# A change to a kernel

A Trainium2 kernel in Tile. Each change is traced through the code before it is run; then its result is given, and at the end why.

## The inputs

From the reference program:

~~~python
D_MODEL = 1024
BATCH = 1
SEQ = 256
DEPTH = 2
HEAD_DIM = 64
RET_HEADS = 4
FOX_HEADS = 4
RWKV_HEADS = 4
RET_W = RET_HEADS * HEAD_DIM
FOX_W = FOX_HEADS * HEAD_DIM
RWKV_W = RWKV_HEADS * HEAD_DIM
RET_CHUNK = 128
FOX_BLOCK = 128
ROPE_BASE = 10000.0
DECAY_LORA = 64
AAA_LORA = 64
GATE_LORA = 128
N_BRANCH = 3
D_FF = -(-(8 * D_MODEL) // (3 * 256)) * 256
NORM_EPS = 1e-6
RET_GN_EPS = 1e-5
RWKV_GN_EPS = 64e-5
RET_COLS = 4 * RET_W
FOX_COLS = 3 * FOX_W + FOX_HEADS
RWKV_COLS = 3 * RWKV_W + DECAY_LORA + AAA_LORA + GATE_LORA
GATE_COLS = N_BRANCH * D_MODEL
IN_COLS = RET_COLS + FOX_COLS + RWKV_COLS + GATE_COLS
kernel_name = "hybrid_retention_fox_rwkv7_gated_block"
_drawn_inputs = setup_inputs
def setup_inputs(seed: int = 0) -> dict:
    key = jax.random.key(seed)
    ks = jax.random.split(key, 32)
    f32 = jnp.float32
    nrm = lambda k, shape, s: (jax.random.normal(k, shape, f32) * s)
    L, D = DEPTH, D_MODEL
    return {
        "x": nrm(ks[0], (BATCH, SEQ, D), 1.0),
        "mix_norm": 1.0 + nrm(ks[1], (L, D), 0.02),
        "w_in": nrm(ks[2], (L, D, IN_COLS), D ** -0.5),
        "ret_gn": 1.0 + nrm(ks[3], (L, RET_W), 0.02),
        "fox_q_norm": 1.0 + nrm(ks[4], (L, HEAD_DIM), 0.02),
        "fox_k_norm": 1.0 + nrm(ks[5], (L, HEAD_DIM), 0.02),
        "fox_f_bias": 2.0 + nrm(ks[6], (L, FOX_HEADS), 0.5),
        "rwkv_mu": jax.random.uniform(ks[7], (L, RWKV_COLS), f32),
        "rwkv_w0": nrm(ks[8], (L, RWKV_W), 0.5),
        "rwkv_w2": nrm(ks[9], (L, DECAY_LORA, RWKV_W), 0.1),
        "rwkv_a0": nrm(ks[10], (L, RWKV_W), 0.1),
        "rwkv_a2": nrm(ks[11], (L, AAA_LORA, RWKV_W), 0.1),
        "rwkv_g2": nrm(ks[12], (L, GATE_LORA, RWKV_W), GATE_LORA ** -0.5),
        "rwkv_k_k": 0.85 + nrm(ks[13], (L, RWKV_W), 0.02),
        "rwkv_k_a": 1.0 + nrm(ks[14], (L, RWKV_W), 0.02),
        "rwkv_r_k": nrm(ks[15], (L, RWKV_W), 0.1),
        "rwkv_gn": 1.0 + nrm(ks[16], (L, RWKV_W), 0.02),
        "p_ret": nrm(ks[17], (L, RET_W, D), RET_W ** -0.5),
        "p_fox": nrm(ks[18], (L, FOX_W, D), FOX_W ** -0.5),
        "p_rwkv": nrm(ks[19], (L, RWKV_W, D), RWKV_W ** -0.5),
        "w_out": nrm(ks[20], (L, D, D), D ** -0.5),
        "ffn_norm": 1.0 + nrm(ks[21], (L, D), 0.02),
        "w_gate_up": nrm(ks[22], (L, D, 2 * D_FF), D ** -0.5),
        "w_down": nrm(ks[23], (L, D_FF, D), D_FF ** -0.5),
    }
def setup_inputs(seed=0):
    import zlib
    import numpy as np
    out = dict(_drawn_inputs(seed))
    spreads = {}
    factors = {'ret_gn': 6.434,
     'fox_q_norm': 8.0,
     'fox_k_norm': 8.0,
     'rwkv_k_k': 64.0,
     'rwkv_k_a': 5.611,
     'rwkv_gn': 6.255,
     'ffn_norm': 4.565}
    for name, (base, spread) in spreads.items():
        noise = np.random.default_rng([zlib.crc32(name.encode()), seed]).standard_normal(out[name].shape)
        drawn = base * np.exp(spread * noise) if base else spread * noise
        out[name] = __import__('jax').numpy.asarray(drawn.astype(out[name].dtype))
    for name, factor in factors.items():
        out[name] = (out[name] * factor).astype(out[name].dtype)
    return out
~~~

## The kernel

This version passes the check below. Parts that the changes do not touch are left out, as marked.

~~~python
from contextlib import ExitStack
import numpy as np
import concourse.bass as bass
import concourse.tile as tile
from concourse import mybir
F32 = mybir.dt.float32
F32R = mybir.dt.float32r
AF = mybir.ActivationFunctionType
ALU = mybir.AluOpType
AX = mybir.AxisListType
P = 128
T = 256
DM = 1024
KT = DM // P
DEPTH = 2
HD = 64
DFF = 2816
FT = DFF // P
C = 32
NC = T // C
NEG = 1e30
HALF_EXP = -0.5 * float(np.exp(-0.5))
def _consts():
    p = np.arange(P)
    f = np.float32
    d = {}
    d["ident"] = np.eye(P, dtype=f)
    d["bones"] = (p[:, None] // HD == p[None, :] // HD).astype(f)
    d["sel"] = (p[:, None] // HD == np.arange(2)[None, :]).astype(f)
    t = np.arange(T)
    d["tri"] = np.stack([(p[:, None] + P * s) <= t[None, :] for s in range(2)], 1).astype(f)
    half = HD // 2
    inv = (10000.0 ** (-np.arange(half, dtype=f) / half)).astype(f)
    ang = (t.astype(f)[None, :] * inv[p % half][:, None]).astype(f)
    d["cos"] = np.cos(ang).astype(f)
    d["sin"] = (np.sin(ang) * np.where(p % HD < half, -1.0, 1.0)[:, None]).astype(f)
    lg = np.log1p(-np.exp2(-5.0 - np.arange(4, dtype=np.float64)))
    dist = t[None, None, :] - p[:, None, None]
    m = np.where(dist >= 0, np.exp(lg[None, :, None] * np.maximum(dist, 0)), 0.0) * HD ** -0.5
    d["retmask"] = m.astype(f)
    causal = np.where(p[None, :] <= p[:, None], 0.0, NEG)
    d["foxmask"] = np.concatenate([np.zeros((P, P)), causal], 1).astype(f)
    d["tinit"] = ((p[:, None, None] // 32) * 8 + np.arange(8)[None, :, None] == np.arange(C)[None, None, :]).astype(f)
    d["smask"] = np.broadcast_to((np.arange(2 * T) % C != 0).astype(f), (P, 2 * T))
    s = p % C
    tt = np.arange(C)
    d["gmask"] = np.concatenate([s[:, None] <= tt[None, :], s[:, None] < tt[None, :]], 1).astype(f)
    krow = (p // C) % 2 == 1
    d["keye"] = ((s[:, None] == tt[None, :]) & krow[:, None]).astype(f)
    d["vrow"] = (krow[:, None] / 64.0).astype(f)
    cols = [1e-6, 1e-6 * 0.5, 1e-5 * 0.5, 64e-5 * 0.5, 1.0, 10 * np.log(2.0), 0.0]
    d["cc"] = np.broadcast_to(np.array(cols, f)[None, :], (P, len(cols)))
    return {k: np.ascontiguousarray(v.reshape(P, -1), dtype=f) for k, v in d.items()}
CONSTS = _consts()
C_SHAPE = {"tri": (2, T), "retmask": (4, T), "tinit": (8, C), "smask": (2, T)}
FETCHED = ("retmask", "cos", "sin", "tinit", "smask")
C_ORDER = [k for k in CONSTS if k not in FETCHED] + list(FETCHED)
C_OFF = {}
_o = 0
for _k in C_ORDER:
    C_OFF[_k] = (_o, CONSTS[_k].shape[1])
    _o += CONSTS[_k].shape[1]
    if _k == C_ORDER[-len(FETCHED) - 1]:
        C_RES = _o
C_TOT = _o
PARAMS = [("mixg", 8), ("ffng", 8), ("mu", 8), ("w0", 2), ("a0", 2), ("kk", 2), ("ka", 2), ("rk", 2),
          ("rgn", 2), ("retgn", 2), ("fq", 1), ("fk", 1), ("fb", 4), ("w2a2", 256), ("g2", 256)]
P_OFF = {}
# ... lines 69 to 72 left out
P_TOT = _o
P_RES = P_OFF["w2a2"][0]
N_IN = 9
def pack_inputs(inp, depth=DEPTH):
    f = {k: np.asarray(v) for k, v in inp.items()}
    out = {}
    def fm(a, n):
        return a.reshape(n, P).T
# ... lines 81 to 83 left out
    for l in range(depth):
        fb = np.broadcast_to(f["fox_f_bias"][l][None, :], (P, 4))
        cols = {
# ... lines 87 to 90 left out
            "fq": np.tile(f["fox_q_norm"][l], 2)[:, None], "fk": np.tile(f["fox_k_norm"][l], 2)[:, None],
            "fb": fb, "w2a2": np.concatenate([f["rwkv_w2"][l], f["rwkv_a2"][l]], 0), "g2": f["rwkv_g2"][l],
        }
        pr.append(np.concatenate([cols[k] for k, _ in PARAMS], 1))
    out["par"] = np.ascontiguousarray(np.stack(pr))
    def tiles(w, cols, nk):
        return w[:, cols].reshape(nk, P, -1, P).transpose(1, 2, 0, 3)
    R, F, W, G = 0, 1024, 1024 + 772, 1024 + 772 + 1024
# ... lines 99 to 113 left out
    pp, wo, wg, wd = [], [], [], []
# ... lines 115 to 127 left out
class Kernel:
    def __init__(self, ctx, tc, d, depth=DEPTH, debug=None):
# ... lines 130 to 133 left out
        self.cp = e(tc.tile_pool(name="cp", bufs=1))
        self.raw = e(tc.tile_pool(name="raw", bufs=2))
        self.spl = e(tc.tile_pool(name="spl", bufs=4))
        self.xp = e(tc.tile_pool(name="xp", bufs=4))
        self.ps = e(tc.tile_pool(name="ps", bufs=4, space=bass.MemoryType.PSUM))
        self.dr = e(tc.tile_pool(name="dr", bufs=1, space=bass.MemoryType.DRAM))
        self.uid = 0
        self.xt = []
        for j in range(4):
            t = self.xp.tile([P, 2, T], F32, tag="x", bufs=5, name=f"x0_{j}")
            nc.sync.dma_start(t, d["xt"][:, 2 * j:2 * j + 2, :])
            self.xt.append(t)
        self.par = []
        for l in range(depth):
            t = self.cp.tile([P, P_RES], F32, name=f"par{l}")
            nc.sync.dma_start(t, d["par"][l, :, 0:P_RES])
            self.par.append(t)
        con = self.cp.tile([P, C_RES], F32, name="con")
# ... lines 152 to 162 left out
    def dc(self, k):
        o, n = C_OFF[k]
        v = self.d["const"][:, o:o + n]
        return v.rearrange("p (a b) -> p a b", a=C_SHAPE[k][0]) if k in C_SHAPE else v
    def prm(self, l, k, i=0, n=1):
        o, w = P_OFF[k]
        return self.par[l][:, o + i:o + i + n]
    def nm(self, s):
        self.uid += 1
        return f"{s}_{self.uid}"
    def blocks(self, src, n, width=P, per=8):
        nc = self.nc
        raw = self.raw.tile([P, 2080], F32, tag="raw", name=self.nm("raw"))
        nc.sync.dma_start(raw[:, :n * width], src)
        got = []
        for s in range(0, n, per):
            m = min(per, n - s)
            r = raw[:, s * width:(s + m) * width]
            hi = self.spl.tile([P, 1040], F32R, tag="whi", name=self.nm("whi"))
            lo = self.spl.tile([P, 1040], F32R, tag="wlo", name=self.nm("wlo"))
# ... lines 183 to 187 left out
    def mm3(self, out, w, x, first, last):
        nc = self.nc
        (wh, wl), (xh, xl) = w, x
        nc.tensor.matmul(out, wh, xh, start=first, stop=False)
        nc.tensor.matmul(out, wh, xl, start=False, stop=False)
        nc.tensor.matmul(out, wl, xh, start=False, stop=last)
    def gemm_pair(self, src, xs):
        ps = self.ps.tile([P, 2, T], F32, tag="mm", name=self.nm("mm"))
        n = len(xs)
        w = []
        for o in range(0, 2 * n, 16):
            m = min(16, 2 * n - o)
            w += self.blocks(src[:, o * P:(o + m) * P], m)
        for m in range(2):
            for k in range(n):
                self.mm3(ps[:, m, :], w[m * n + k], xs[k], k == 0, k == n - 1)
        return ps
    def rsqrt(self, pool, tag, ss, scale, eps_half, shape, bufs=None):
        nc = self.nc
        z = pool.tile(shape, F32, tag=tag, bufs=bufs, name=self.nm("z"))
        y = pool.tile(shape, F32, tag=tag, bufs=bufs, name=self.nm("y"))
        u = pool.tile(shape, F32, tag=tag, bufs=bufs, name=self.nm("u"))
        nc.vector.tensor_scalar(out=z, in0=ss, scalar1=0.5 * scale, scalar2=eps_half, op0=ALU.mult, op1=ALU.add)
        nc.scalar.activation(y, z, AF.Ln, scale=2.0)
        nc.scalar.activation(y, y, AF.Exp, scale=-0.5)
        nc.scalar.activation(u, y, AF.Square)
        nc.vector.scalar_tensor_tensor(out=u, in0=u, scalar=-1.0, in1=z, op0=ALU.mult, op1=ALU.mult)
        nc.vector.scalar_tensor_tensor(out=y, in0=u, scalar=1.5, in1=y, op0=ALU.add, op1=ALU.mult)
        return y
    def split(self, pool, src, shape, tags, scale=None):
        nc = self.nc
        hi = pool.tile(shape, F32R, tag=tags[0], name=self.nm("hi"))
        lo = pool.tile(shape, F32R, tag=tags[1], name=self.nm("lo"))
        hf = hi.bitcast(F32)
        if scale is None:
            nc.scalar.copy(hi, src)
            nc.vector.tensor_tensor(out=lo, in0=src, in1=hf, op=ALU.subtract)
        else:
            nc.scalar.activation(hi, src, AF.Copy, scale=scale)
            nc.vector.scalar_tensor_tensor(out=lo, in0=src, scalar=scale, in1=hf, op0=ALU.mult, op1=ALU.subtract)
        return hi, lo
    def norm(self, l, gname, natural):
        nc = self.nc
        xs = []
        acc = self.xp.tile([P, 2, T], F32, tag="acc", bufs=1, name=self.nm("acc"))
        for j in range(4):
            x = self.xt[j]
            hi = self.xp.tile([P, 2, T], F32R, tag="xh", name=self.nm("xh"))
            lo = self.xp.tile([P, 2, T], F32R, tag="xl", name=self.nm("xl"))
# ... lines 237 to 244 left out
            else:
                sq = self.xp.tile([P, 2, T], F32, tag="sq", bufs=1, name=self.nm("sq"))
                nc.scalar.activation(sq, x, AF.Square)
                nc.vector.tensor_tensor(out=acc, in0=acc, in1=sq, op=ALU.add)
        tot = self.xp.tile([P, T], F32, tag="tot", bufs=1, name=self.nm("tot"))
        nc.vector.tensor_tensor(out=tot, in0=acc[:, 0, :], in1=acc[:, 1, :], op=ALU.add)
        pss = self.ps.tile([P, T], F32, tag="mm", name=self.nm("pss"))
        nc.tensor.matmul(pss, self.c["tri"][:, 0, P:], tot, start=True, stop=True)
        rstd = self.rsqrt(self.xp, "rs", pss, 1.0 / DM, 0.5e-6, [P, T], 3)
        rn = None
        if natural:
            pn = self.ps.tile([P, 2], F32, tag="mm", name=self.nm("pn"))
            for t in range(2):
                nc.tensor.matmul(pn[:, t:t + 1], tot[:, t * P:(t + 1) * P], self.c["tri"][:, 0, P:P + 1], start=True, stop=True)
            rn = self.rsqrt(self.xp, "rn", pn, 1.0 / DM, 0.5e-6, [P, 2])
        return xs, rstd, rn
    def mm3n(self, out, x, w, s, first, last):
        nc = self.nc
        (wh, wl), (xh, xl) = w, x
        nc.tensor.matmul(out, xh[:, s], wh, start=first, stop=False)
        nc.tensor.matmul(out, xh[:, s], wl, start=False, stop=False)
        nc.tensor.matmul(out, xl[:, s], wh, start=False, stop=last)
    def win(self, l, j, xs):
        return self.gemm_pair(self.d["win"][l, j], xs)
    def gemm_v(self, src, width, xs):
        ps = [self.ps.tile([P, width], F32, tag="mm", name=self.nm("mv")) for _ in range(2)]
        w = self.blocks(src, KT, width=width, per=4)
        for k in range(KT):
            for t in range(2):
                self.mm3n(ps[t], xs[k], w[k], slice(t * P, (t + 1) * P), k == 0, k == KT - 1)
        return ps
    def b2(self, ap):
        return ap.unsqueeze(1).broadcast_to([P, 2, T])
    def layer(self, l):
        tc, nc, d = self.tc, self.nc, self.d
        xs, rstd, rn = self.norm(l, "mixg", True)
        with ExitStack() as st:
            e = st.enter_context
            self.big = e(tc.tile_pool(name="big", bufs=1))
            self.t2 = e(tc.tile_pool(name="t2", bufs=13))
            self.sm = e(tc.tile_pool(name="sm", bufs=1))
            self.mixers(l, xs, rstd, rn)
            mx = []
            for j in range(4):
                ps = self.ps.tile([P, 2, T], F32, tag="mm", name=self.nm("pt"))
# ... lines 290 to 295 left out
            for j in range(4):
                ps = self.gemm_pair(d["wo"][l, j], mx)
                x = self.xp.tile([P, 2, T], F32, tag="x", bufs=5, name=self.nm("x"))
# ... lines 299 to 305 left out
        rw = self.rwkv_in(l, xs, rstd)
# ... lines 307 to 309 left out
        def step(n):
            try:
                clock[n] += next(run[n])
            except StopIteration:
                del run[n], clock[n]
            for m, g in self.start:
                run[m], clock[m] = g, clock["gemm"]
            self.start = []
# ... lines 318 to 322 left out
    def gemms(self, l, xs, rstd, rn):
# ... lines 324 to 326 left out
        for _ in self.fox_in(l, xs, rstd, rn, fx):
# ... lines 328 to 330 left out
        for _ in self.ret_in(l, xs, rstd, rn, rt):
# ... lines 332 to 334 left out
        sc = self.sm.tile([P, 2], F32, name="gsc")
        nc.vector.tensor_scalar(out=sc, in0=rn, scalar1=0.5, scalar2=None, op0=ALU.mult)
        gates = {}
        for b in (0, 1, 2):
            for c in range(2):
                ps = [self.ps.tile([P, 512], F32, tag="mm", name=self.nm("mg")) for _ in range(2)]
# ... lines 341 to 346 left out
                for t in range(2):
                    g = self.big.tile([P, 512], F32, tag="gate", bufs=8, name=self.nm("gate"))
# ... lines 349 to 352 left out
            for bb in ((0, 1) if b == 1 else (2,)):
# ... lines 354 to 358 left out
                for c in range(2):
                    for t in range(2):
                        ps = self.ps.tile([P, 512], F32, tag="mm", name=self.nm("pp"))
# ... lines 362 to 370 left out
    def ffn(self, l):
        tc, nc, d = self.tc, self.nc, self.d
        xs, rstd, _ = self.norm(l, "ffng", False)
        hs = []
        with ExitStack() as st:
            e = st.enter_context
            hp = e(tc.tile_pool(name="hp", bufs=1))
            ft = e(tc.tile_pool(name="ft", bufs=3))
            for j in range(FT // 2):
                pg = self.gemm_pair(d["wg"][l, j, 0], xs)
                pu = self.gemm_pair(d["wg"][l, j, 1], xs)
                t = ft.tile([P, 2, T], F32, tag="t", name=self.nm("t"))
                nc.vector.tensor_tensor(out=t, in0=pg, in1=self.b2(rstd), op=ALU.mult)
                nc.scalar.activation(t, t, AF.Silu)
                h = ft.tile([P, 2, T], F32, tag="h", name=self.nm("h"))
# ... lines 386 to 388 left out
            for j in range(4):
                ps = self.gemm_pair(d["wd"][l, j], hs)
                t = ft.tile([P, 2, T], F32, tag="t", name=self.nm("t"))
                nc.vector.tensor_tensor(out=t, in0=ps, in1=self.b2(rstd), op=ALU.mult)
                x = self.xp.tile([P, 2, T], F32, tag="x", bufs=5, name=self.nm("x"))
                nc.gpsimd.tensor_tensor(out=x, in0=self.xt[j], in1=t, op=ALU.add)
                self.xt[j] = x
    def t512(self, name, dt=F32):
        return self.t2.tile([P, 2, T], dt, tag="t2", name=self.nm(name))
    def rwkv_in(self, l, xs, rstd):
        nc = self.nc
        rav = self.big.tile([P, 2 * NC, 96], F32, tag="q6", bufs=1, name=self.nm("rav"))
        r = self.t512("r")
        k = self.t512("k")
        v = self.t512("v")
        wg = self.t512("wg")
        dst = [r, k, v, wg]
        for j in range(4):
            ps = self.win(l, j, xs)
            pj = self.big.tile([P, 2, T + 1], F32, tag="pj", bufs=2, name=self.nm("pj"))
            nc.gpsimd.memset(pj[:, :, 0:1], 0.0)
            nc.vector.tensor_tensor(out=pj[:, :, 1:], in0=ps, in1=self.b2(rstd), op=ALU.mult)
            dd = self.t512("dd")
            nc.gpsimd.tensor_tensor(out=dd, in0=pj[:, :, 0:T], in1=pj[:, :, 1:], op=ALU.subtract)
            for i in range(2):
                m = 2 * j + i
                nc.vector.scalar_tensor_tensor(out=dst[j][:, i, :], in0=dd[:, i, :], scalar=self.prm(l, "mu", m),
                                               in1=pj[:, i, 1:], op0=ALU.mult, op1=ALU.add)
        return r, k, v, wg, rav
    @staticmethod
    def ch(ap):
        return ap.rearrange("p a (c t) -> p (a c) t", t=C)
    def rwkv(self, l, rw):
        nc, c = self.nc, self.c
        r, k, v, wg, rav = rw
        big, sm = self.big, self.sm
        pt = lambda n: self.ps.tile([P, 2, T], F32, tag="rw", bufs=2, name=self.nm(n))
        ch = self.ch
        fl = lambda t: t.rearrange("p a t -> p (a t)")
        xw = sm.tile([P, T], F32, name="xw")
        nc.scalar.activation(xw[:64, :], wg[0:64, 0, :], AF.Tanh)
        sg = sm.tile([P, T], F32, name="sg")
# ... lines 431 to 435 left out
        pw, pa = pt("pw"), pt("pa")
# ... lines 437 to 439 left out
        hb = sm.tile([P, 12], F32, name="hb")
# ... lines 441 to 455 left out
        smask = self.t512("smask")
        nc.sync.dma_start(smask, self.dc("smask"))
        nc.vector.tensor_tensor_scan(out=fl(sc), data0=fl(smask), data1=fl(tw), initial=0.0, op0=ALU.mult, op1=ALU.add)
        pp = big.tile([P, 2 * NC, C + 1], F32, name="pdec")
# ... lines 460 to 479 left out
        bk = big.tile([P, 2 * NC, 2 * C], F32, tag="q4", bufs=7, name=self.nm("bk"))
# ... lines 481 to 491 left out
        rs = self.t2.tile([P, 2, NC, C], F32, tag="t2", name=self.nm("rs"))
        r4 = rav.rearrange("p (a c) x -> p a c x", a=2)
        p4 = pp.rearrange("p (a c) x -> p a c x", a=2)
# ... lines 495 to 505 left out
        gg = big.tile([P, 2 * NC, 160], F32, name="gg")
        nc.gpsimd.tensor_copy(gg[:, :, 128:160], c["keye"].unsqueeze(1).broadcast_to([P, 2 * NC, C]))
        for a in range(2):
            pgm = self.ps.tile([P, NC, 64], F32, tag="rw", bufs=2, name=self.nm("pgm"))
            for q in range(NC):
                for h in range(2):
                    s = slice(h * 64, h * 64 + 64)
                    nc.tensor.matmul(pgm[s, q, :], bk[s, a * NC + q, :], rav[s, a * NC + q, 0:64], start=True, stop=True)
            nc.vector.tensor_tensor(out=gg[:, a * NC:(a + 1) * NC, 64:128], in0=pgm,
                                    in1=c["gmask"].unsqueeze(1).broadcast_to([P, NC, 64]), op=ALU.mult)
        yield 8.0
        d1 = self.dr.tile([2, 2 * NC, C, C], F32, name=f"d1_{l}")
        d2 = self.dr.tile([32, C, C], F32, name=f"d2_{l}")
        for h in range(2):
            nc.sync.dma_start(d1[h].rearrange("q s t -> s q t"), gg[h * 64:h * 64 + 32, :, 96:128])
        lt = big.tile([P, C, C], F32, tag="q4", bufs=7, name=self.nm("lt"))
        d1f = d1.rearrange("h q s t -> (h q) (s t)")
        for g4 in range(4):
            nc.sync.dma_start(lt[g4 * 32:(g4 + 1) * 32].rearrange("p s t -> p (s t)"), d1f)
        nc.gpsimd.memset(lt.rearrange("p s t -> p (s t)")[:, 0:C * C:C + 1], 1.0)
        ti = big.tile([P, 8, C], F32, name="ti")
        nc.sync.dma_start(ti, self.dc("tinit"))
        idn = c["ident"]
        ma = big.tile([P, 2 * NC, 128], F32, tag="q8", bufs=2, name=self.nm("ma"))
        for which in range(2):
            for a in range(2):
                qs = slice(a * NC, (a + 1) * NC)
                ptr = self.ps.tile([P, NC, 64], F32, tag="rw", bufs=2, name=self.nm("ptr"))
                for q in range(NC):
                    for h in range(2):
                        s = slice(h * 64, h * 64 + 64)
                        src = rav[s, a * NC + q, 32:96] if which == 0 else bk[s, a * NC + q, :]
                        nc.tensor.matmul(ptr[s, q, :], src, idn[s, s], start=True, stop=True)
                if which == 0:
                    mean = sm.tile([P, NC], F32, tag="mean", bufs=2, name=self.nm("mean"))
                    nc.vector.tensor_reduce(out=mean, in_=ptr, axis=AX.X, op=ALU.add)
                    nc.vector.tensor_scalar(out=mean, in0=mean, scalar1=c["vrow"], scalar2=None, op0=ALU.mult)
                    nc.vector.tensor_tensor(out=ma[:, qs, 64:128], in0=ptr,
                                            in1=mean.unsqueeze(2).broadcast_to([P, NC, 64]), op=ALU.subtract)
                else:
                    nc.scalar.copy(gg[:, qs, 0:64], ptr)
            yield 4.0
        for a in range(2):
            qs = slice(a * NC, (a + 1) * NC)
            pm = self.ps.tile([P, NC, 64], F32, tag="rw", bufs=2, name=self.nm("pm"))
            for q in range(NC):
                for h in range(2):
                    s = slice(h * 64, h * 64 + 64)
                    s2 = slice(h * 64 + 32, h * 64 + 64)
                    nc.tensor.matmul(pm[s, q, :], gg[s2, a * NC + q, 96:160], ma[s2, a * NC + q, 64:128], start=True, stop=True,
                                     tile_position=(h * 64 + 32, h * 64))
            nc.scalar.copy(ma[:, qs, 0:64], pm)
        tt = big.tile([P, 2 * NC, 64], F32, tag="q4", bufs=7, name=self.nm("tt"))
        nc.gpsimd.memset(tt, 0.0)
        nc.gpsimd.tensor_copy(tt[:, :, C:], c["keye"].unsqueeze(1).broadcast_to([P, 2 * NC, C]))
        yield 3.0
        tmp = big.tile([P, 8, C], F32, name="ttmp")
        for i in range(1, C):
            n = i + 1
            for g4 in range(2):
                cs = slice(4 * g4, 4 * g4 + 4)
                nc.vector.tensor_tensor(out=tmp[:, cs, 0:n], in0=ti[:, cs, 0:n],
                                        in1=lt[:, 0:n, i].unsqueeze(1).broadcast_to([P, 4, n]), op=ALU.mult)
            for g4 in range(2):
                cs = slice(4 * g4, 4 * g4 + 4)
                nc.vector.tensor_reduce(out=ti[:, cs, i], in_=tmp[:, cs, 0:n], axis=AX.X, op=ALU.add)
            if i % 6 == 0:
                yield 4.0
        for g4 in range(4):
            nc.sync.dma_start(d2[:, g4 * 8:(g4 + 1) * 8, :].rearrange("q c j -> q (c j)"),
                              ti[g4 * 32:(g4 + 1) * 32].rearrange("p c j -> p (c j)"))
        for h in range(2):
            nc.sync.dma_start(tt[h * 64:h * 64 + 32, :, 0:C], d2[h * 16:(h + 1) * 16].rearrange("q c j -> c q j"))
        yield 6.0
        uw = big.tile([P, 2 * NC, 128], F32, tag="q8", bufs=2, name=self.nm("uw"))
        for i in range(0, 2 * NC, 4):
            pu = self.ps.tile([P, 4, 128], F32, tag="rw", bufs=2, name=self.nm("pu"))
            for q in range(4):
                for h in range(2):
                    s = slice(h * 64, h * 64 + 64)
                    nc.tensor.matmul(pu[s, q, :], tt[s, i + q, :], ma[s, i + q, :], start=True, stop=True)
            nc.scalar.copy(uw[:, i:i + 4, :], pu)
        yield 4.0
        ar = big.tile([P, 2, NC, 96], F32, tag="q6", bufs=1, name=self.nm("ar"))
        for q0, q1 in ((1, 5), (5, NC)):
            for a in range(2):
                pa = self.ps.tile([P, q1 - q0, 96], F32, tag="rw", bufs=2, name=self.nm("par"))
                for q in range(q0, q1):
                    i = a * NC + q
                    for h in range(2):
                        s = slice(h * 64, h * 64 + 64)
                        s2 = slice(h * 64, h * 64 + 32)
                        nc.tensor.matmul(pa[s, q - q0, :], uw[s2, i, 64:128], gg[s2, i, 0:96], start=True, stop=True,
                                         tile_position=(h * 64, h * 64))
                nc.vector.tensor_tensor(out=ar[:, a, q0:q1, :], in0=pa, op=ALU.mult,
                                        in1=p4[:, a, q0 - 1:q1 - 1, C:C + 1].broadcast_to([P, q1 - q0, 96]))
        nc.vector.tensor_tensor(out=ar[:, :, 1:, 64:96], in0=ar[:, :, 1:, 64:96], in1=rs[:, :, 1:, :], op=ALU.add)
        yield 4.0
        S = [[None] * NC for _ in range(2)]
        for q in range(NC - 1):
            for a in range(2):
                i = a * NC + q
                pS = self.ps.tile([P, 64], F32, tag="rw", bufs=2, name=self.nm("pS"))
                for h in range(2):
                    s = slice(h * 64, h * 64 + 64)
                    nc.tensor.matmul(pS[s, :], gg[s, i, 0:64], uw[s, i, 0:64], start=True, stop=q == 0)
                    if q:
                        nc.tensor.matmul(pS[s, :], ar[s, a, q, 0:64], S[a][q - 1][s, :], start=False, stop=True)
                ns = sm.tile([P, 64], F32, tag="S", bufs=14, name=self.nm("S"))
                if q == 0:
                    nc.vector.tensor_copy(ns, pS)
                else:
                    nc.vector.scalar_tensor_tensor(out=ns, in0=S[a][q - 1], scalar=pp[:, i - 1, C:C + 1], in1=pS, op0=ALU.mult, op1=ALU.add)
                S[a][q] = ns
            yield 1.5
        py = self.ps.tile([P, 2, NC, C], F32, tag="ry", bufs=1, name=self.nm("py"))
        for q in range(NC):
            for a in range(2):
                for h in range(2):
                    s = slice(h * 64, h * 64 + 64)
                    i = a * NC + q
                    nc.tensor.matmul(py[s, a, q, :], uw[s, i, 0:64], gg[s, i, 64:96], start=True, stop=q == 0)
                    if q:
                        nc.tensor.matmul(py[s, a, q, :], S[a][q - 1][s, :], ar[s, a, q, 64:96], start=False, stop=True)
        yield 2.0
        pyf = py.rearrange("p a c t -> p (a c t)")
        ysq = self.t512("ysq")
        nc.scalar.activation(fl(ysq), pyf, AF.Square)
        pv = pt("pv")
        nc.tensor.matmul(fl(pv), c["bones"], fl(ysq), start=True, stop=True)
        rsd = self.rsqrt(self.t2, "t2", pv, 1.0 / HD, 0.5 * 64e-5, [P, 2, T])
        yn = self.t512("yn")
        for a in range(2):
# ... lines 639 to 644 left out
    def fox_in(self, l, xs, rstd, rn, got):
# ... lines 646 to 653 left out
        z = self.sm.tile([P, 2, 4], F32, name="fz")
# ... lines 655 to 660 left out
    def fox(self, l, fx):
        nc, c = self.nc, self.c
        q, k, v, z = fx
        big, sm = self.big, self.sm
        fl = lambda t: t.rearrange("p a t -> p (a t)")
        pt = lambda n, shape: self.ps.tile(shape, F32, tag="fr", bufs=1, name=self.nm(n))
        na, lf = sm.tile([P, 2, 4], F32, name="na"), sm.tile([P, 2, 4], F32, name="lf")
# ... lines 668 to 673 left out
            nc.tensor.matmul(pc[0:4, :], lf[:, t, :], c["tri"][:, t, :], start=t == 0, stop=t == 1)
        crow = sm.tile([4, T], F32, name="crow")
        nc.scalar.copy(crow, pc[0:4, :])
        dc = self.dr.tile([4, T], F32, name=f"dc_{l}")
        nc.sync.dma_start(dc, crow)
        ck = big.tile([P, 4, T], F32, tag="q4", bufs=7, name=self.nm("ck"))
        nc.sync.dma_start(ck.rearrange("p h t -> p (h t)"), dc.rearrange("h t -> (h t)").partition_broadcast(P))
        pq = pt("pcq", [P, 2, 4])
        nc.tensor.matmul(pq[:, 0, :], c["tri"][:, 0, 0:P], lf[:, 0, :], start=True, stop=True)
        nc.tensor.matmul(pq[:, 1, :], c["tri"][:, 0, P:T], lf[:, 0, :], start=True, stop=False)
        nc.tensor.matmul(pq[:, 1, :], c["tri"][:, 1, P:T], lf[:, 1, :], start=False, stop=True)
        cq = sm.tile([P, 2, 4], F32, name="cq")
# ... lines 686 to 692 left out
        gqk = sm.tile([P, 1], F32, name="gqk")
# ... lines 694 to 704 left out
        pT0 = big.tile([P, 4, T], F32, tag="q4", bufs=7, name=self.nm("pT0"))
        pT1 = self.t2.tile([P, 4, P], F32, tag="t2", name=self.nm("pT1"))
        for t in range(2):
            n = P * (t + 1)
            lg = big.tile([P, 4, T], F32, tag="q4", bufs=7, name=self.nm("lg"))
            for h in range(4):
                a, s = h // 2, slice((h % 2) * 64, (h % 2) * 64 + 64)
                pl = self.ps.tile([P, T], F32, tag="fr", bufs=1, name=self.nm("pl"))
                nc.tensor.matmul(pl[:, 0:n], q[s, a, t * P:(t + 1) * P], k[s, a, 0:n], start=True, stop=True)
                bias = self.sm.tile([P, T], F32, tag="fbias", bufs=2, name=self.nm("fbias"))
# ... lines 715 to 718 left out
            nmx = sm.tile([P, 4], F32, tag="nmx", bufs=2, name=self.nm("nmx"))
            nc.vector.tensor_reduce(out=nmx, in_=lg[:, :, 0:n], axis=AX.X, op=ALU.max, negate=True)
            sums = sm.tile([P, 4], F32, tag="sums", bufs=2, name=self.nm("sums"))
            for h in range(4):
                nc.scalar.activation(lg[:, h, 0:n], lg[:, h, 0:n], AF.Exp, bias=nmx[:, h:h + 1], accum_out=sums[:, h:h + 1])
            rc = sm.tile([P, 4], F32, tag="rc", bufs=2, name=self.nm("rc"))
# ... lines 725 to 727 left out
            for b in range(t + 1):
                px = self.ps.tile([P, 4, P], F32, tag="fr", bufs=1, name=self.nm("px"))
# ... lines 730 to 736 left out
        py = self.ps.tile([P, 2, T], F32, tag="fr", bufs=1, name=self.nm("pyf"))
# ... lines 738 to 745 left out
    def ret_in(self, l, xs, rstd, rn, got):
        nc = self.nc
        qk = self.big.tile([P, 4, T], F32, tag="q4", bufs=7, name=self.nm("rqk"))
# ... lines 749 to 753 left out
        ps = self.win(l, 8, xs)
# ... lines 755 to 757 left out
        v = self.t2.tile([P, 2, 4, 64], F32, tag="t2", name=self.nm("rv"))
# ... lines 759 to 762 left out
    def ret(self, l, rt):
        nc, c = self.nc, self.c
        qk, g, v = rt
        big, sm = self.big, self.sm
        fl = lambda t: t.rearrange("p a t -> p (a t)")
        b4 = lambda ap: ap.unsqueeze(1).broadcast_to([P, 4, T])
        sw = big.tile([P, 4, T], F32, tag="q4", bufs=7, name=self.nm("rsw"))
# ... lines 770 to 779 left out
        vm = sm.tile([P, 2, 4], F32, name="vm")
# ... lines 781 to 787 left out
        gh = sm.tile([P, 2], F32, name="rgh")
        nc.gpsimd.tensor_scalar(out=gh, in0=self.prm(l, "retgn", 0, 2), scalar1=0.5, scalar2=None, op0=ALU.mult)
        sc = big.tile([P, 4, T], F32, tag="q4", bufs=7, name=self.nm("rsc"))
        sc1 = self.t2.tile([P, 4, P], F32, tag="t2", name=self.nm("rsc1"))
        rmask = big.tile([P, 4, T], F32, tag="q4", bufs=7, name=self.nm("rmask"))
        nc.sync.dma_start(rmask, self.dc("retmask"))
        for h in range(4):
            a, s = h // 2, slice((h % 2) * 64, (h % 2) * 64 + 64)
            ps = self.ps.tile([P, 384], F32, tag="fr", bufs=1, name=self.nm("psc"))
# ... lines 797 to 801 left out
        py = self.ps.tile([P, 2, T], F32, tag="fr", bufs=1, name=self.nm("pyr"))
# ... lines 803 to 811 left out
        pv = self.ps.tile([P, 2, T], F32, tag="fr", bufs=1, name=self.nm("pvr"))
        nc.tensor.matmul(fl(pv), c["bones"], fl(sq), start=True, stop=True)
        rs = self.rsqrt(self.t2, "t2", pv, 1.0 / HD, 0.5e-5, [P, 2, T])
# ... lines 815 to 819 left out
    def dbg(self, name, l, t):
        ap = self.debug.get((name, l))
        if ap is not None:
            o = self.t512("dbg")
            self.nc.vector.tensor_copy(o, t)
            self.nc.sync.dma_start(ap, o)
    def finish(self):
        for j in range(4):
            self.nc.sync.dma_start(self.d["out"][:, 2 * j:2 * j + 2, :], self.xt[j])
def build(tc, d, depth=DEPTH, debug=None):
    with ExitStack() as ctx:
        k = Kernel(ctx, tc, d, depth, debug)
        for l in range(depth):
            k.layer(l)
        k.finish()
def kernel(**inputs):
# ... lines 836 to 840 left out
    for n, a in packed.items():
        arrays[f"in_{n}"] = a
        d[n] = nc.dram_tensor(f"in_{n}", a.shape, mybir.dt.from_np(a.dtype), kind="ExternalInput").ap()
    d["out"] = nc.dram_tensor("out_0_dram", (P, KT, T), F32, kind="ExternalOutput").ap()
# ... lines 845 to 850 left out
~~~

## The check

Each version is built for the chip and then run in the instruction-level simulator with its race detector on. The run must end, and the outputs must be finite and agree with the reference within bounds. A version can fail by a data race, a semaphore race, a deadlock, NaN or inf, wrong values, a read of memory that it has not written, or a refusal by the build. The simulator fills memory that was never written with NaN and refuses most reads of bytes that still belong to an earlier tile. Tile gives a tile its slot at its first write; tiles of one tag take their slots in the order in which the code first writes them, while other ready work may be reordered; a deadlock over slots is found when the kernel is built.

## Change 1, to the kernel above

~~~diff
--- before.py
+++ after.py
@@ -16,8 +16,9 @@
 HD = 64
 DFF = 2816
 FT = DFF // P
-C = 32
+C = 64
 NC = T // C
+B = 32
 NEG = 1e30
 HALF_EXP = -0.5 * float(np.exp(-0.5))
 def _consts():
@@ -40,19 +41,16 @@
     d["retmask"] = m.astype(f)
     causal = np.where(p[None, :] <= p[:, None], 0.0, NEG)
     d["foxmask"] = np.concatenate([np.zeros((P, P)), causal], 1).astype(f)
-    d["tinit"] = ((p[:, None, None] // 32) * 8 + np.arange(8)[None, :, None] == np.arange(C)[None, None, :]).astype(f)
+    d["tinit"] = ((p[:, None, None] // 32) * 8 + np.arange(8)[None, :, None] == np.arange(B)[None, None, :]).astype(f)
     d["smask"] = np.broadcast_to((np.arange(2 * T) % C != 0).astype(f), (P, 2 * T))
     s = p % C
     tt = np.arange(C)
     d["gmask"] = np.concatenate([s[:, None] <= tt[None, :], s[:, None] < tt[None, :]], 1).astype(f)
-    krow = (p // C) % 2 == 1
-    d["keye"] = ((s[:, None] == tt[None, :]) & krow[:, None]).astype(f)
-    d["vrow"] = (krow[:, None] / 64.0).astype(f)
     cols = [1e-6, 1e-6 * 0.5, 1e-5 * 0.5, 64e-5 * 0.5, 1.0, 10 * np.log(2.0), 0.0]
     d["cc"] = np.broadcast_to(np.array(cols, f)[None, :], (P, len(cols)))
     return {k: np.ascontiguousarray(v.reshape(P, -1), dtype=f) for k, v in d.items()}
 CONSTS = _consts()
-C_SHAPE = {"tri": (2, T), "retmask": (4, T), "tinit": (8, C), "smask": (2, T)}
+C_SHAPE = {"tri": (2, T), "retmask": (4, T), "tinit": (8, B), "smask": (2, T)}
 FETCHED = ("retmask", "cos", "sin", "tinit", "smask")
 C_ORDER = [k for k in CONSTS if k not in FETCHED] + list(FETCHED)
 C_OFF = {}
@@ -397,7 +395,7 @@
         return self.t2.tile([P, 2, T], dt, tag="t2", name=self.nm(name))
     def rwkv_in(self, l, xs, rstd):
         nc = self.nc
-        rav = self.big.tile([P, 2 * NC, 96], F32, tag="q6", bufs=1, name=self.nm("rav"))
+        rav = self.big.tile([P, 2 * NC, 3 * C], F32, tag="q6", bufs=1, name=self.nm("rav"))
         r = self.t512("r")
         k = self.t512("k")
         v = self.t512("v")
@@ -503,64 +501,63 @@
         bon = self.t512("bon")
         nc.vector.tensor_tensor(out=bon, in0=v, in1=pb, op=ALU.mult)
         yield 3.0
-        gg = big.tile([P, 2 * NC, 160], F32, name="gg")
-        nc.gpsimd.tensor_copy(gg[:, :, 128:160], c["keye"].unsqueeze(1).broadcast_to([P, 2 * NC, C]))
+        NU = 4 * NC
+        unit = lambda a, q, h: (a * NC + q) * 2 + h
+        hs = (slice(0, 64), slice(64, P))
+        gg = big.tile([P, NU, 3 * C], F32, name="gg")
         for a in range(2):
-            pgm = self.ps.tile([P, NC, 64], F32, tag="rw", bufs=2, name=self.nm("pgm"))
-            for q in range(NC):
-                for h in range(2):
-                    s = slice(h * 64, h * 64 + 64)
-                    nc.tensor.matmul(pgm[s, q, :], bk[s, a * NC + q, :], rav[s, a * NC + q, 0:64], start=True, stop=True)
-            nc.vector.tensor_tensor(out=gg[:, a * NC:(a + 1) * NC, 64:128], in0=pgm,
-                                    in1=c["gmask"].unsqueeze(1).broadcast_to([P, NC, 64]), op=ALU.mult)
-        yield 8.0
-        d1 = self.dr.tile([2, 2 * NC, C, C], F32, name=f"d1_{l}")
-        d2 = self.dr.tile([32, C, C], F32, name=f"d2_{l}")
+            for q0 in range(0, NC, 2):
+                pgm = self.ps.tile([P, 4, 2 * C], F32, tag="rw", bufs=2, name=self.nm("pgm"))
+                for q in (q0, q0 + 1):
+                    for h in range(2):
+                        nc.tensor.matmul(pgm[:, (q - q0) * 2 + h, :], bk[hs[h], a * NC + q, :], rav[hs[h], a * NC + q, 0:2 * C],
+                                         start=True, stop=True)
+                u = unit(a, q0, 0)
+                nc.vector.tensor_tensor(out=gg[:, u:u + 4, C:], in0=pgm,
+                                        in1=c["gmask"].unsqueeze(1).broadcast_to([P, 4, 2 * C]), op=ALU.mult)
+        yield 6.0
+        d1 = self.dr.tile([2, NU, B, B], F32, name=f"d1_{l}")
+        d2 = self.dr.tile([32, B, B], F32, name=f"d2_{l}")
         for h in range(2):
-            nc.sync.dma_start(d1[h].rearrange("q s t -> s q t"), gg[h * 64:h * 64 + 32, :, 96:128])
-        lt = big.tile([P, C, C], F32, tag="q4", bufs=7, name=self.nm("lt"))
-        d1f = d1.rearrange("h q s t -> (h q) (s t)")
+            o = h * B
+            nc.sync.dma_start(d1[h].rearrange("u s t -> s u t"), gg[o:o + B, :, 2 * C + o:2 * C + o + B])
+        lt = big.tile([P, B, B], F32, tag="q4", bufs=7, name=self.nm("lt"))
+        d1f = d1.rearrange("h u s t -> (h u) (s t)")
         for g4 in range(4):
             nc.sync.dma_start(lt[g4 * 32:(g4 + 1) * 32].rearrange("p s t -> p (s t)"), d1f)
-        nc.gpsimd.memset(lt.rearrange("p s t -> p (s t)")[:, 0:C * C:C + 1], 1.0)
-        ti = big.tile([P, 8, C], F32, name="ti")
+        nc.gpsimd.memset(lt.rearrange("p s t -> p (s t)")[:, 0:B * B:B + 1], 1.0)
+        ti = big.tile([P, 8, B], F32, name="ti")
         nc.sync.dma_start(ti, self.dc("tinit"))
         idn = c["ident"]
-        ma = big.tile([P, 2 * NC, 128], F32, tag="q8", bufs=2, name=self.nm("ma"))
+        ma = big.tile([P, NU, 2 * C], F32, tag="q8", bufs=2, name=self.nm("ma"))
+        uw = big.tile([P, NU, 2 * C], F32, tag="q8", bufs=2, name=self.nm("uw"))
         for which in range(2):
             for a in range(2):
-                qs = slice(a * NC, (a + 1) * NC)
-                ptr = self.ps.tile([P, NC, 64], F32, tag="rw", bufs=2, name=self.nm("ptr"))
+                us = slice(a * 2 * NC, (a + 1) * 2 * NC)
+                ptr = self.ps.tile([P, 2 * NC, 64], F32, tag="rw", bufs=2, name=self.nm("ptr"))
                 for q in range(NC):
-                    for h in range(2):
-                        s = slice(h * 64, h * 64 + 64)
-                        src = rav[s, a * NC + q, 32:96] if which == 0 else bk[s, a * NC + q, :]
-                        nc.tensor.matmul(ptr[s, q, :], src, idn[s, s], start=True, stop=True)
-                if which == 0:
-                    mean = sm.tile([P, NC], F32, tag="mean", bufs=2, name=self.nm("mean"))
-                    nc.vector.tensor_reduce(out=mean, in_=ptr, axis=AX.X, op=ALU.add)
-                    nc.vector.tensor_scalar(out=mean, in0=mean, scalar1=c["vrow"], scalar2=None, op0=ALU.mult)
-                    nc.vector.tensor_tensor(out=ma[:, qs, 64:128], in0=ptr,
-                                            in1=mean.unsqueeze(2).broadcast_to([P, NC, 64]), op=ALU.subtract)
+                    src = bk[:, a * NC + q, :] if which else rav[:, a * NC + q, C:]
+                    nc.tensor.transpose(ptr[:, 2 * q:2 * q + 2, :].rearrange("p h d -> p (h d)"), src, idn)
+                if which:
+                    nc.scalar.copy(gg[:, us, 0:C], ptr)
                 else:
-                    nc.scalar.copy(gg[:, qs, 0:64], ptr)
-            yield 4.0
-        for a in range(2):
-            qs = slice(a * NC, (a + 1) * NC)
-            pm = self.ps.tile([P, NC, 64], F32, tag="rw", bufs=2, name=self.nm("pm"))
-            for q in range(NC):
-                for h in range(2):
-                    s = slice(h * 64, h * 64 + 64)
-                    s2 = slice(h * 64 + 32, h * 64 + 64)
-                    nc.tensor.matmul(pm[s, q, :], gg[s2, a * NC + q, 96:160], ma[s2, a * NC + q, 64:128], start=True, stop=True,
-                                     tile_position=(h * 64 + 32, h * 64))
-            nc.scalar.copy(ma[:, qs, 0:64], pm)
-        tt = big.tile([P, 2 * NC, 64], F32, tag="q4", bufs=7, name=self.nm("tt"))
-        nc.gpsimd.memset(tt, 0.0)
-        nc.gpsimd.tensor_copy(tt[:, :, C:], c["keye"].unsqueeze(1).broadcast_to([P, 2 * NC, C]))
+                    nc.scalar.copy(ma[0:64, us, C:], ptr[0:64])
+                    mean = sm.tile([P, 2 * NC], F32, tag="mean", bufs=2, name=self.nm("mean"))
+                    nc.vector.tensor_reduce(out=mean[64:P], in_=ptr[64:P], axis=AX.X, op=ALU.add)
+                    nc.vector.scalar_tensor_tensor(out=uw[64:P, us, 0:C], in0=mean[64:P].unsqueeze(2).broadcast_to([64, 2 * NC, 64]),
+                                                   scalar=-1.0 / HD, in1=ptr[64:P], op0=ALU.mult, op1=ALU.add)
+            yield 3.0
+        for u0 in range(0, NU, 8):
+            pm = self.ps.tile([P, 8, 64], F32, tag="rw", bufs=2, name=self.nm("pm"))
+            for u in range(8):
+                nc.tensor.matmul(pm[0:64, u, :], gg[64:P, u0 + u, 2 * C:], uw[64:P, u0 + u, 0:C], start=True, stop=True,
+                                 tile_position=(64, 0))
+            nc.scalar.copy(ma[0:64, u0:u0 + 8, 0:C], pm[0:64])
+        tt = big.tile([P, NU, C], F32, tag="q4", bufs=7, name=self.nm("tt"))
+        nc.gpsimd.memset(tt[B:C, :, 0:B], 0.0)
         yield 3.0
-        tmp = big.tile([P, 8, C], F32, name="ttmp")
-        for i in range(1, C):
+        tmp = big.tile([P, 8, B], F32, name="ttmp")
+        for i in range(1, B):
             n = i + 1
             for g4 in range(2):
                 cs = slice(4 * g4, 4 * g4 + 4)
@@ -575,58 +572,66 @@
             nc.sync.dma_start(d2[:, g4 * 8:(g4 + 1) * 8, :].rearrange("q c j -> q (c j)"),
                               ti[g4 * 32:(g4 + 1) * 32].rearrange("p c j -> p (c j)"))
         for h in range(2):
-            nc.sync.dma_start(tt[h * 64:h * 64 + 32, :, 0:C], d2[h * 16:(h + 1) * 16].rearrange("q c j -> c q j"))
+            o = h * B
+            nc.sync.dma_start(tt[o:o + B, :, o:o + B], d2[h * NU:(h + 1) * NU].rearrange("u c j -> c u j"))
         yield 6.0
-        uw = big.tile([P, 2 * NC, 128], F32, tag="q8", bufs=2, name=self.nm("uw"))
-        for i in range(0, 2 * NC, 4):
-            pu = self.ps.tile([P, 4, 128], F32, tag="rw", bufs=2, name=self.nm("pu"))
-            for q in range(4):
+        t1 = self.t2.tile([P, NU, B], F32, tag="t2", name=self.nm("t1"))
+        nc.vector.transpose(t1[0:B], tt[0:B, :, 0:B])
+        v1 = self.t2.tile([P, NU, B], F32, tag="t2", name=self.nm("v1"))
+        px = self.ps.tile([P, NU, B], F32, tag="rw", bufs=2, name=self.nm("px1"))
+        for u in range(NU):
+            nc.tensor.matmul(px[B:C, u, :], gg[0:B, u, 2 * C + B:], t1[0:B, u, :], start=True, stop=True, tile_position=(0, B))
+        nc.scalar.copy(v1[B:C], px[B:C])
+        px = self.ps.tile([P, NU, B], F32, tag="rw", bufs=2, name=self.nm("px2"))
+        for u in range(NU):
+            nc.tensor.matmul(px[0:B, u, :], v1[B:C, u, :], tt[B:C, u, B:], start=True, stop=True, tile_position=(B, 0))
+        nc.scalar.copy(tt[0:B, :, B:], px[0:B])
+        yield 4.0
+        for u0 in range(0, NU, 4):
+            pu = self.ps.tile([P, 4, 2 * C], F32, tag="rw", bufs=2, name=self.nm("pu"))
+            for u in range(4):
+                nc.tensor.matmul(pu[0:64, u, :], tt[0:64, u0 + u, :], ma[0:64, u0 + u, :], start=True, stop=True)
+            nc.scalar.copy(uw[0:64, u0:u0 + 4, :], pu[0:64])
+        yield 4.0
+        ar = big.tile([P, 2, NC, 2 * C], F32, tag="q4", bufs=7, name=self.nm("ar"))
+        for a in range(2):
+            pa = self.ps.tile([P, NC - 1, 2 * C], F32, tag="rw", bufs=2, name=self.nm("par"))
+            for q in range(1, NC):
                 for h in range(2):
-                    s = slice(h * 64, h * 64 + 64)
-                    nc.tensor.matmul(pu[s, q, :], tt[s, i + q, :], ma[s, i + q, :], start=True, stop=True)
-            nc.scalar.copy(uw[:, i:i + 4, :], pu)
-        yield 4.0
-        ar = big.tile([P, 2, NC, 96], F32, tag="q6", bufs=1, name=self.nm("ar"))
-        for q0, q1 in ((1, 5), (5, NC)):
-            for a in range(2):
-                pa = self.ps.tile([P, q1 - q0, 96], F32, tag="rw", bufs=2, name=self.nm("par"))
-                for q in range(q0, q1):
-                    i = a * NC + q
-                    for h in range(2):
-                        s = slice(h * 64, h * 64 + 64)
-                        s2 = slice(h * 64, h * 64 + 32)
-                        nc.tensor.matmul(pa[s, q - q0, :], uw[s2, i, 64:128], gg[s2, i, 0:96], start=True, stop=True,
-                                         tile_position=(h * 64, h * 64))
-                nc.vector.tensor_tensor(out=ar[:, a, q0:q1, :], in0=pa, op=ALU.mult,
-                                        in1=p4[:, a, q0 - 1:q1 - 1, C:C + 1].broadcast_to([P, q1 - q0, 96]))
-        nc.vector.tensor_tensor(out=ar[:, :, 1:, 64:96], in0=ar[:, :, 1:, 64:96], in1=rs[:, :, 1:, :], op=ALU.add)
-        yield 4.0
+                    u = unit(a, q, h)
+                    nc.tensor.matmul(pa[hs[h], q - 1, :], uw[0:64, u, C:], gg[0:64, u, 0:2 * C], start=True, stop=True,
+                                     tile_position=(0, h * 64))
+            nc.vector.tensor_tensor(out=ar[:, a, 1:, :], in0=pa, op=ALU.mult,
+                                    in1=p4[:, a, 0:NC - 1, C:C + 1].broadcast_to([P, NC - 1, 2 * C]))
+        nc.vector.tensor_tensor(out=ar[:, :, 1:, C:], in0=ar[:, :, 1:, C:], in1=rs[:, :, 1:, :], op=ALU.add)
+        yield 3.0
         S = [[None] * NC for _ in range(2)]
         for q in range(NC - 1):
             for a in range(2):
-                i = a * NC + q
                 pS = self.ps.tile([P, 64], F32, tag="rw", bufs=2, name=self.nm("pS"))
                 for h in range(2):
-                    s = slice(h * 64, h * 64 + 64)
-                    nc.tensor.matmul(pS[s, :], gg[s, i, 0:64], uw[s, i, 0:64], start=True, stop=q == 0)
+                    u = unit(a, q, h)
+                    nc.tensor.matmul(pS[hs[h], :], gg[:, u, 0:C], uw[:, u, 0:C], start=True, stop=q == 0,
+                                     tile_position=(0, h * 64))
                     if q:
-                        nc.tensor.matmul(pS[s, :], ar[s, a, q, 0:64], S[a][q - 1][s, :], start=False, stop=True)
-                ns = sm.tile([P, 64], F32, tag="S", bufs=14, name=self.nm("S"))
+                        nc.tensor.matmul(pS[hs[h], :], ar[hs[h], a, q, 0:C], S[a][q - 1][hs[h], :], start=False, stop=True)
+                ns = sm.tile([P, 64], F32, tag="S", bufs=2 * NC - 2, name=self.nm("S"))
                 if q == 0:
                     nc.vector.tensor_copy(ns, pS)
                 else:
-                    nc.vector.scalar_tensor_tensor(out=ns, in0=S[a][q - 1], scalar=pp[:, i - 1, C:C + 1], in1=pS, op0=ALU.mult, op1=ALU.add)
+                    nc.vector.scalar_tensor_tensor(out=ns, in0=S[a][q - 1], scalar=pp[:, a * NC + q - 1, C:C + 1], in1=pS,
+                                                   op0=ALU.mult, op1=ALU.add)
                 S[a][q] = ns
             yield 1.5
         py = self.ps.tile([P, 2, NC, C], F32, tag="ry", bufs=1, name=self.nm("py"))
         for q in range(NC):
             for a in range(2):
                 for h in range(2):
-                    s = slice(h * 64, h * 64 + 64)
-                    i = a * NC + q
-                    nc.tensor.matmul(py[s, a, q, :], uw[s, i, 0:64], gg[s, i, 64:96], start=True, stop=q == 0)
+                    u = unit(a, q, h)
+                    nc.tensor.matmul(py[hs[h], a, q, :], uw[:, u, 0:C], gg[:, u, C:2 * C], start=True, stop=q == 0,
+                                     tile_position=(0, h * 64))
                     if q:
-                        nc.tensor.matmul(py[s, a, q, :], S[a][q - 1][s, :], ar[s, a, q, 64:96], start=False, stop=True)
+                        nc.tensor.matmul(py[hs[h], a, q, :], S[a][q - 1][hs[h], :], ar[hs[h], a, q, C:], start=False, stop=True)
         yield 2.0
         pyf = py.rearrange("p a c t -> p (a c t)")
         ysq = self.t512("ysq")
~~~

### Trace

1. Hunks in diff order.
- `C = 64`, `B = 32`: NC becomes 4, and every shape written with C or NC follows (`pp` [P,8,65], `bk` [P,8,128], `rs` [P,2,4,64], `smask`, `gmask` 128 wide).
- Constants: `tinit` is sized by B; `keye` and `vrow` are removed.
- `rav` (tag q6) becomes [P,8,192].
- `gg` becomes [P,16,192]; `pgm` (tag rw) becomes [P,4,128], written on all 128 partitions by matmuls with inputs at `hs[h]`.
- `d1`, `d2`, `lt`, `ti` are sized by B; `ma` and `uw` (tag q8, bufs 2) become [P,16,128], with `uw` declared earlier.
- `ptr` is written by `nc.tensor.transpose`; `pm` uses `tile_position=(64, 0)`; `tt` becomes [P,16,64] with a partial memset.
- New `t1`, `v1` (tag t2), `px1`, `px2` (tag rw), and a VectorE transpose.
- `pu`, `pa`, `pS`, `py` are re-indexed by `unit`; `ar` moves to tag q4; tag S has 6 slots.

2. Does PSUM still fit? `pgm` is 4·128·4 = 2048 B. `ptr` and `pm` are 8·64·4 = 2048 B. `px` is 16·32·4 = 2048 B, `pu` 2048 B, `pa` 3·128·4 = 1536 B, `py` 2·4·64·4 = 2048 B. Each is one bank. Tags: mm 4 + rw 2 + ry 1 + fr 1 = 8 banks, unchanged.

3. Does SBUF still fit? Bytes per partition, old to new:
- `gg`: 16·160·4 = 10240 to 16·192·4 = 12288 (+2048).
- q6: 6144 both ways. q8: 8192 per slot both ways.
- q4: `bk`, `lt`, `tt`, `ar` are each 4096, the existing slot size.
- `pp`: 2112 to 2080. Tag S: 14·256 to 6·256 (−2048).
- Resident constants: `gmask` +64 columns, `keye` −32, `vrow` −1, so +124.
The net growth is about 100 B. The full total cannot be formed, because lines of `__init__` and the mixers are left out.

4. The `pgm` matmuls, first trip a=0, q0=0. The line is `nc.tensor.matmul(pgm[:, (q - q0) * 2 + h, :], bk[hs[h], a * NC + q, :], rav[hs[h], a * NC + q, 0:2 * C], start=True, stop=True)`.
- q=0, h=0: inputs on partitions 0–63, K=64, M=128, N=128; output `pgm[:, 0, :]`, partitions 0–127, bytes 0–511.
- q=0, h=1: inputs on partitions 64–127; output `pgm[:, 1, :]`, partitions 0–127, bytes 512–1023.
- q=1: slots 2 and 3, again row starts 0 and 64. The last trip, a=1, q0=2, has the same pattern on units 12–15.
The Trainium skill, "TensorE: Matmul & The Clock Gate", says the row tile follows the start partition of the inputs, and that matmuls in distinct row groups run concurrently, starting nanoseconds apart. So h=0 is row tile 0 and h=1 is row tile 64, and these are direct neighbours on TensorE.

5. Do those two writes collide? Both cover all four quadrants of the one bank that holds `pgm`. The Trainium skill, "PSUM — Partial Sum Buffer", says different row tiles may not access the same bank at once, that software must synchronise them, and that two such writes into one bank × quadrant raise the collision error or give wrong sums. Different columns in the bank do not separate them. What could order them? The two outputs are disjoint columns, so neither instruction depends on the other's data. They write one tile, and Tile gives two TensorE instructions queue order only, which is not enough across row tiles. No printed line puts a wait between h=0 and h=1. The old line wrote `pgm[s, q, :]`: h=0 went to quadrants 0–1 and h=1 to quadrants 2–3, so no bank × quadrant was shared. The change removes that separation, and the conflict is present on every trip.

6. A related pattern in `pS` and `py`. For q ≥ 1, h=1: the first matmul reads `gg[:, u, 0:C]` with K=128 and writes partitions 64–127; the second reads `ar[hs[1], ...]` from row 64 and accumulates on the same bytes. The K=128 matmul occupies every row group, so the two share rows of the array, unlike step 5. The Trainium skill does not say how a mix of tiling sizes in one bank is treated; this is left as a possible, later fault. The h=0 accumulate writes quadrants 0–1 and the next h=1 start writes quadrants 2–3, and each group finishes before the next `start=True` on its quadrants, so no written-bits are cleared mid-group.

7. Who writes `gg` before each read? Columns 64–191 come from the masked multiply, units 0–3, 4–7, 8–11, 12–15. Columns 0–63 come from `nc.scalar.copy(gg[:, us, 0:C], ptr)`, units 0–7 and 8–15, all partitions. `d1` reads `gg[0:32, :, 128:160]` and `gg[32:64, :, 160:192]`, the two diagonal blocks. `d1f` has 2·16 = 32 rows, matching each 32-partition slice of `lt`. All reads are covered.

8. The transposes. `src` is `rav[:, i, 64:192]` or `bk[:, i, :]`, 128×128 fp32, into `ptr[:, 2q:2q+2, :]`. Output column h·64+d lands in slot 2q+h, which is `unit(a,q,h)` minus 8a. All four use the full array. `mean[64:P]` is written and read on 64–127 only; the `scalar_tensor_tensor` has one SBUF input and one PSUM input, both starting at partition 64, which is legal for VectorE.

9. `ma` and `uw`. `ma[0:64, :, C:]` comes from `ptr[0:64]`, `ma[0:64, :, 0:C]` from `pm[0:64]`; `pu` reads only `ma[0:64]`. `uw[64:P, :, 0:C]` is written before `pm` reads it; `uw[0:64, :, :]` comes from `pu`. Later reads are `uw[0:64, u, C:]` and `uw[:, u, 0:C]`; the unwritten `uw[64:P, :, C:]` is never touched. Two live tiles need two q8 slots, and bufs is 2. All sixteen `pm` matmuls share row tile 64.

10. `tt`. `[32:64, :, 0:32]` is the memset, the diagonal blocks come by DMA from `d2[0:16]` and `d2[16:32]`, and `[0:32, :, 32:64]` comes from `px2`. `pu` reads `tt[0:64]`, fully written by then. `t1[0:32]` is sixteen 32×32 block transposes, the form VectorE supports. `px1` uses row tile 0 throughout and `px2` row tile 32 throughout, in separate tiles, with `v1` between them as a true dependency. The product is tt00 · L01 · tt11, consistent with a block inverse.

11. Slots. S: q = 0..2 times a = 0..1 gives 6 tiles for 6 slots. Tag q4 gains `ar` (7 slots) and t2 gains `t1`, `v1` (13 slots). Their peak depends on the interleave in `mixers` and on `fox`, `ret`, which are partly left out. `ar[:, :, 0]` is unwritten and never read: the matmuls read `ar` only under `if q`. Lines 460–505 of `rwkv`, which fill `rav` and `bk`, are also not printed and are untouched by the diff.

12. Weighing. PSUM space, shapes and first-write coverage close. The `pgm` conflict of steps 4–5 holds on every schedule and is the first changed code to run. The mixed-size accumulation of step 6 and any precision loss from the longer chunk are only possible and come later; slot pressure is only possible too, and a deadlock over slots would be found when the kernel is built. The forecast is a PSUM bank conflict between row tiles 0 and 64 writing the `pgm` bank, reported as a data race.

Verdict before the run: it fails with a data race (chance of passing: 14 in 100).

### Result

The version failed with a data race.

~~~text
PsumBankConflict: PSUM bank conflict (core 0): PE WRITE(pgm_120_831) and the earlier PE WRITE(pgm_120_831) both use PSUM bank 5, partitions 0-31, and nothing orders them: the earlier instruction is PE instruction #490 and engine PE is only synchronized with PE instructions through #456. PSUM collision: two Tensor Engine matmuls from different row tiles (stationary operands at SBUF partitions 0 and 64, tiling mode 64x128) write the same PSUM bank quadrant (partitions 0-127 and 0-127) without ordering. The PE array runs different row tiles of one tiling mode concurrently; on trn2 this is NRT error 1004 (PSUM_COLLISION) at 4 or more fp32 columns per matmul and silently wrong sums at 1-2 columns.
Prior Instruction I-832 :  PE Matmult out=[dt.float32@pgm_120_831_set:[[512, 128], [1, 128]]] in=[dt.float32@rav_22_155_set:[[1536, 64], [1, 128]], dt.float32@bk_97_667_set:[[1024, 64], [1, 128]]] start_tensor_calc=True stop_tensor_calc=True tile_size=(64, 128) tile_position=(0, 0) 
Current Instruction I-833 :  PE Matmult out=[dt.float32@pgm_120_831_set+128:[[512, 128], [1, 128]]] in=[dt.float32@rav_22_155_set+98304:[[1536, 64], [1, 128]], dt.float32@bk_97_667_set+65536:[[1024, 64], [1, 128]]] start_tensor_calc=True stop_tensor_calc=True tile_size=(64, 128) tile_position=(64, 0) 
~~~

## Trying a fix

Steps 4 and 5 found it: I-832 and I-833 are the h=0 and h=1 matmuls of `pgm_120_831`, at row tiles 0 and 64, both over partitions 0-127 of bank 5. Each row tile needs its own PSUM tile.

~~~diff
--- before.py
+++ after.py
@@ -507,13 +507,11 @@
         gg = big.tile([P, NU, 3 * C], F32, name="gg")
         for a in range(2):
-            for q0 in range(0, NC, 2):
-                pgm = self.ps.tile([P, 4, 2 * C], F32, tag="rw", bufs=2, name=self.nm("pgm"))
-                for q in (q0, q0 + 1):
-                    for h in range(2):
-                        nc.tensor.matmul(pgm[:, (q - q0) * 2 + h, :], bk[hs[h], a * NC + q, :], rav[hs[h], a * NC + q, 0:2 * C],
-                                         start=True, stop=True)
-                u = unit(a, q0, 0)
-                nc.vector.tensor_tensor(out=gg[:, u:u + 4, C:], in0=pgm,
-                                        in1=c["gmask"].unsqueeze(1).broadcast_to([P, 4, 2 * C]), op=ALU.mult)
+            for h in range(2):
+                pgm = self.ps.tile([P, NC, 2 * C], F32, tag="rw", bufs=2, name=self.nm("pgm"))
+                for q in range(NC):
+                    nc.tensor.matmul(pgm[:, q, :], bk[hs[h], a * NC + q, :], rav[hs[h], a * NC + q, 0:2 * C],
+                                     start=True, stop=True)
+                nc.vector.tensor_tensor(out=gg[:, unit(a, 0, h):unit(a, NC, 0):2, C:], in0=pgm,
+                                        in1=c["gmask"].unsqueeze(1).broadcast_to([P, NC, 2 * C]), op=ALU.mult)
         yield 6.0
         d1 = self.dr.tile([2, NU, B, B], F32, name=f"d1_{l}")
~~~

Each `pgm` now holds one h and one row tile; two live tiles take different banks, and a reused slot waits for the masked multiply. There are still four 2048-byte tiles, and the step-2 slices of `gg` cover all 16 units. New is only the strided output. The first fault may have hidden trouble in the mixed K=128 and K=64 accumulation of `pS` and `py`, or in the VectorE transpose, so passing is likely but not sure. Chance of passing: 71 in 100.

The patched version passed the check.

The pass confirms that a `pgm` tile per h closes the reported conflict, and the strided write of `gg` agrees with the reference; the patched version was not run on a chip. This cures the fault: each `pgm` tile now takes one row tile, with no wait between the two tiles added. The matmuls of h=0 and h=1 no longer alternate; they meet only where one tile's matmuls end.

## Why change 1 failed

The rule is that two row tiles of one tiling mode may not write one bank × quadrant unordered. It comes from the message and from the Trainium skill, "PSUM — Partial Sum Buffer", which agree. The kernel before the change alternated the same row tiles, but `pgm[s, q, :]` gave each its own quadrants.

A chip would be harmed: at 128 fp32 columns per matmul, above the threshold of 4, trn2 raises error 1004.

The trace in hindsight. Steps 4 and 5 decided it, and they hold. One detail of step 1 is false: `smask` keeps its width of `2 * T`, and only its zero pattern follows `C`. Two more details are too wide: step 11 counts lines 460–505 as not printed, though the lines that make `bk`, `rs`, `r4` and `p4` are printed, and step 12 calls the `pgm` conflict the first changed code to run, though the changed `rav` tile and the changed constants come earlier.

The second suspect, in step 6, the K=128 matmul followed by a 64-row accumulate in `pS` and `py`, stands unchanged in the patched version, so the check accepts it; its behaviour on a chip is not shown. That pass also settles, for the check only, the SBUF total left open in step 3, the q4 and t2 slot peaks of step 11, and precision with the longer chunk.

Steps 3 and 11 rested on left-out lines, among them the unprinted code that fills `rav` and `bk`, which had to survive `C = 64`.

To carry over. Where matmuls of one tiling mode run on different row tiles (here inputs starting at partitions 0 and 64), check that no two row tiles write one PSUM bank × quadrant unordered; a change that widens the output partitions, as here, can bring this about. Disjoint columns do not separate them; disjoint quadrants, a PSUM tile per row tile or a wait between them does.
